# A change to a kernel

A Trainium2 kernel in raw Bass. Each change is traced through the code before it is run; then its result is given, and at the end why.

## The inputs

From the reference program:

~~~python
D_MODEL = 1024
BATCH = 1
SEQ = 256
DEPTH = 2
N_MIXERS = 2
N_POOL_GROUPS = 4
POOL_GROUP = D_MODEL // N_POOL_GROUPS
POOL_WINDOWS = (2, 4, 8, 16)
N_HEADS = 16
QK_NOPE = 64
QK_ROPE = 32
V_HEAD = 64
Q_LORA = D_MODEL // 4
KV_LORA = D_MODEL // 8
ROPE_THETA = 10000.0
D_FF = 11 * D_MODEL // 4
Q_BLOCK = 128
EPS = 1e-6
N_MOD = 9
N_POOL_LAYERS = (DEPTH + 1) // 2
N_MLA_LAYERS = DEPTH // 2
ATTN_SCALE = (QK_NOPE + QK_ROPE) ** -0.5
DEPTH_2 = 1
N_HEADS_A = 8
N_KV_HEADS_A = 2
HEAD_DIM_A = 64
IDX_HEADS = 8
IDX_DIM = 64
TOPK_MAX = 256
CONV_CH = 512
CONV_WIDTH = 31
N_MEM = 256
MEM_HEADS = 4
MEM_HEAD_DIM = 128
N_BRANCHES = 3
N_GROUPS = 4
EXPERTS_PER_GROUP = 8
N_EXPERTS = N_GROUPS * EXPERTS_PER_GROUP
TOP_K_INNER = 2
D_FF_EXPERT = 256
IN_COLS = sum(SPLIT_SIZES)
_drawn_inputs = setup_inputs
def setup_inputs(seed=0):
    out = dict(first_inputs(seed))
    for name, value in second_inputs(seed + 1).items():
        if name != "x":
            out[name + "_2"] = value
    return out
def setup_inputs(seed=0):
    import zlib
    import numpy as np
    out = dict(_drawn_inputs(seed))
    spreads = {}
    factors = {'pool_b': 2.883,
     'mla_q_norm': 4.269,
     'g_mix_2': 3.305,
     'b_gate_2': 8.0,
     'g_qa_2': 8.0,
     'g_ka_2': 8.0,
     'g_idx_k_2': 5.437,
     'conv_b_2': 8.0,
     'ln_g_2': 15.05,
     'ln_b_2': 37.712,
     'g_mem_2': 8.0,
     'g_qm_2': 8.0,
     'g_km_2': 8.0,
     'b_rg_2': 64.0,
     'b_re_2': 58.167,
     'g_ffn_2': 7.681}
    for name, (base, spread) in spreads.items():
        noise = np.random.default_rng([zlib.crc32(name.encode()), seed]).standard_normal(out[name].shape)
        drawn = base * np.exp(spread * noise) if base else spread * noise
        out[name] = __import__('jax').numpy.asarray(drawn.astype(out[name].dtype))
    for name, factor in factors.items():
        out[name] = (out[name] * factor).astype(out[name].dtype)
    return out
~~~

## The kernel

This version passes the check below. Parts that the changes do not touch are left out, as marked.

~~~python
from contextlib import ExitStack
import numpy as np
import concourse.bass as bass
from concourse import mybir
F32 = mybir.dt.float32
F32R = mybir.dt.float32r
I32 = mybir.dt.int32
AF = mybir.ActivationFunctionType
ALU = mybir.AluOpType
AX_X = mybir.AxisListType.X
P = 128
T = 2
S = 256
D = 1024
# ... lines 15 to 46 left out
    def put(self, *name):
        self.n += 1
        if name:
            self.same(*name)
        return 1
# ... lines 52 to 71 left out
        self.later, self.rate, self.after = Later(), 1.5, None
        self.holder = {}
    def wait_ge(self, sem, value):
        if value > self.top.get(sem.name, 0):
            self.e.wait_ge(sem, value)
            self.top[sem.name] = value
    def own(self):
        self.wait_ge(self.sem, self.values.n)
# ... lines 80 to 82 left out
        if bank in self.holder:
# ... lines 84 to 176 left out
def build(nc, I, out_ap):
    ctx = ExitStack()
    with ctx:
# ... lines 180 to 183 left out
        pe_done, act_done, dve_done = sem("pe_done"), sem("act_done"), sem("dve_done")
        tp, ta, tv = Values(), Values(), Values()
        PS = ctx.enter_context(nc.psum_tensor("banks", [P, 8, 512], F32))
# ... lines 187 to 195 left out
        G = [Gs[:, i, :] for i in range(3)]
# ... lines 197 to 207 left out
        st = sb("st", [P, 278])
# ... lines 209 to 221 left out
        def ypsum2(t):
            return PS[:, 2 * t:2 * t + 2, :].rearrange("p a b -> p (a b)")
# ... lines 224 to 236 left out
        xn = Arena()(T, D)
        xf = xn.rearrange("p a b -> p (a b)")
        XN_END = T * D
        dgx = [xn[:, 0, t * P:(t + 1) * P] for t in range(T)]
# ... lines 241 to 245 left out
        stk0, stk1, stk2 = G[2][0:8, 256:384], G[2][0:96, 0:128], G[2][0:48, 128:256]
# ... lines 247 to 261 left out
        mrow = xn
# ... lines 263 to 273 left out
        pT4 = [G[0][:, 0:512], G[0][:, 512:1024]]
# ... lines 275 to 293 left out
        gm = [G[1].rearrange("p (t n) -> p t n", t=T), ca]
        gc = QK.rearrange("p t a b -> p (t a b)")[:, 0:2048].rearrange("p (c t n) -> p c t n", c=2, t=T)
        yc = G[0].rearrange("p (k n) -> p k n", n=S)
        ht = G[2]
# ... lines 298 to 316 left out
        gx = xn
# ... lines 318 to 419 left out
        def tile_products(pe, u, kk, n, k, t, lhi, llo, ready, banks, s0, s1, cols=None):
# ... lines 421 to 437 left out
        def linear(pe, key, K, lhi, llo, ready, banks, first=True, last=True, mid=None, tiles=T, done=None,
                   by_tile=False, mid_k=None):
# ... lines 440 to 457 left out
        def linear_by_tile(pe, key, held, k0, K, lhi, llo, ready, banks, begin=True, mid=None, done=None,
                           mid_at=None):
# ... lines 460 to 535 left out
        def ada_end_dve(dve, a, b):
# ... lines 537 to 539 left out
            if kind == 2:
                g = G[s % 3][:, half * 512:half * 512 + 512]
                dve.wait_ge(loaded(f"G{s}"), 16)
# ... lines 543 to 629 left out
        def squares_act(act, dst, src, *name, junk=full[:, :, :].rearrange("p a b -> p (a b)")):
            act.own()
            act.e.activation(junk, src, AF.Square, accum_out=dst).then_inc(act_done, ta.put(*name))
        def diag_act(act, q, wait_x, **kw):
            for t in range(T):
                wait_x(t)
                squares_act(act, st[:, 4 + t:5 + t], x[:, t, :], "xsq", q, t, **kw)
# ... lines 637 to 705 left out
            if s:
                turn_pe(pe, s, KD, lambda t, k: x[:, t, k * P:(k + 1) * P],
                        lambda: pe.wait_ge(dve_done, tv("dg", s, 1)), bk=turn_banks(s), diag=True, last=("tf",))
        def pre_act(act, s):
            act.later.flush()
            if s:
                diag_act(act, s, lambda t: act.wait_ge(dve_done, tv("x", s - 1, t)))
                silu_table_act(act)
                v_act(act)
                scaled_act(act, s, KD, hh)
        def pre_dve(dve, s):
            dve.later.flush()
            if s:
                v_dve(dve)
                diag_dve(dve, s)
                dve.end = main_units
                split_low(dve, dve.unit_at)
                scaled_dve(dve, s, KD, hh, hl, *modulated(s), bk=turn_banks(s))
        def post_act(act, s, *name):
            act.wait_ge(loaded("sum4"), 16)
            act.e.activation(st[:, 258:259], sum4[:, 0:1], AF.Sqrt).then_inc(act_done, ta.put())
            act.wait_ge(pe_done, tp(*name))
            squares_act(act, st[:, 4:5], ypsum2(0), "sq", s, 0)
            act.wait_ge(dve_done, tv("mul", s, 1))
            squares_act(act, st[:, 5:6], ypsum2(1), "sq", s, 1)
            rstd_act(act, ("post", s), st[:, 4:6], D)
        def post_dve(dve, s, weight, *name):
            dve.wait_ge(pe_done, tp(*name))
            dve.own()
            dve.e.tensor_tensor(xn[:, 1, :], ypsum2(1), G[s % 3], ALU.mult).then_inc(dve_done, tv.put("mul", s, 1))
            dve.wait_ge(act_done, ta("sq", s, 0))
            dve.e.tensor_tensor(xn[:, 0, :], ypsum2(0), G[s % 3], ALU.mult).then_inc(dve_done, tv.put("mul", s, 0))
            dve.wait_ge(act_done, ta("sq", s, 1))
            update_dve(dve, s, weight)
        def update_dve(dve, s, weight):
            rstd_dve(dve, ("post", s), st[:, 6:8], st[:, 4:6], D, weight)
            dve.own()
            for t in range(T):
                dve.e.scalar_tensor_tensor(x[:, t, :], xn[:, t, :], st[:, 6 + t:7 + t], x[:, t, :], ALU.mult,
                                           ALU.add).then_inc(dve_done, tv.put("x", s, t))
        def modulated(q):
            return lambda k: ab[:, q, 0, k:k + 1], lambda k: ab[:, q, 1, k:k + 1]
        def edge_frees(pe, s):
            for t in range(T):
                for b in YB[t]:
                    pe.frees(b, dve_done, tv, "x", s, t)
        def y_frees(pe, *name):
            for t in range(T):
                for b in YB[t]:
                    pe.frees(b, dve_done, tv, *name)
        y_junk = AR[:, XN_END:XN_END + D]
        EDGE_BANKS = (4, 5, 6, 7)
        def edge_part(t, g):
            return full[:, g // 2, (g % 2) * 256:(g % 2) * 256 + 256].rearrange("p (k n) -> p k n", n=P)
        def edge_columns(buf, t, g):
            return buf[:, 2 * g:2 * g + 2, t * P:(t + 1) * P]
        def edge_turn_pe(pe, q, t):
            pe.wait_ge(dve_done, tv("dg", q, t))
            for g in range(4):
                b = EDGE_BANKS[g]
                pe.take(b)
                for k in (2 * g, 2 * g + 1):
                    mm = pe.e.matmul(PB[b][:, (k % 2) * P:(k % 2 + 1) * P], x[:, t, k * P:(k + 1) * P], dgx[t],
                                     start=True, stop=True)
                mm.then_inc(pe_done, tp.put("T", q, t, g))
                pe.frees(b, dve_done, tv, "tf", q, t, g)
        def edge_ready(pe, q):
            return lambda k, t: pe.wait_ge(dve_done, tv("tl", q, t, k // 2))
        def edge_pe(pe, s, q, key, banks, done):
            keep_busy(pe, EDGE_BANKS[3], 16)
            edge_turn_pe(pe, q, 0)
            linear_by_tile(pe, key, 4, 0, KD, lh, ll, edge_ready(pe, q), banks,
                           mid=lambda: edge_turn_pe(pe, q, 1), mid_at=3, done=done)
        def edge_act(act, s, q, key, silu, more=True):
            def high(t, g):
                act.wait_ge(dve_done, tv("tf", q, t, g))
                act.e.activation(edge_columns(hh, t, g), edge_part(t, g), AF.Copy).then_inc(
                    act_done, ta.put("th", q, t, g))
            def x_root(t):
                rstd_act(act, ("diag", q, t), st[:, 104 + t:105 + t], D, o=2 + t)
            act.wait_ge(loaded("sum4"), 16)
            act.e.activation(st[:, 258:259], sum4[:, 0:1], AF.Sqrt).then_inc(act_done, ta.put())
            for t in range(T):
# ... lines 789 to 797 stand in the diff
            squares_act(act, st[:, 105:106], x[:, 1, :], junk=xn[:, 1, :])
            x_root(1)
            for t in range(T):
                for g in range(2 - 2 * t, 4):
                    high(t, g)
                if t == 0 and silu:
                    silu_table_act(act)
            held_act(act, key, 4)
            if more:
                split_high(act, act.unit_at + NUNIT - 2)
        def edge_dve(dve, s, q, key, weight, scale, bias, more=True):
            def scaled(t, g):
                b = EDGE_BANKS[g]
                dve.wait_ge(pe_done, tp("T", q, t, g))
                dve.own()
                for k in (2 * g, 2 * g + 1):
                    dve.e.tensor_scalar(edge_part(t, g)[:, k % 2, :], PB[b][:, (k % 2) * P:(k % 2 + 1) * P], scale(k),
                                        bias(k), ALU.mult, ALU.add).then_inc(dve_done, tv.put())
                tv.same("tf", q, t, g)
            def low(t, g):
                dve.wait_ge(act_done, ta("th", q, t, g))
                dve.e.tensor_tensor(edge_columns(hl, t, g), edge_part(t, g), edge_columns(hh, t, g).bitcast(F32),
                                    ALU.subtract).then_inc(dve_done, tv.put("tl", q, t, g))
            def update(t):
                dve.own()
                dve.e.scalar_tensor_tensor(x[:, t, :], xn[:, t, :], st[:, 102 + t:103 + t], x[:, t, :], ALU.mult,
                                           ALU.add).then_inc(dve_done, tv.put("x", s, t))
            def x_rstd(t):
                rstd_dve(dve, ("diag", q, t), st[:, 106 + t:107 + t], st[:, 104 + t:105 + t], D, o=2 + t)
                dve.own()
# ... lines 828 to 835 stand in the diff
            y_gain(0)
            y_rstd(0)
            update(0)
            y_gain(1)
            x_rstd(0)
            y_rstd(1)
            scaled(0, 0)
            scaled(0, 1)
            low(0, 0)
            update(1)
            low(0, 1)
            scaled(0, 2)
            scaled(0, 3)
            low(0, 2)
            x_rstd(1)
            low(0, 3)
            scaled(1, 0)
            scaled(1, 1)
            low(1, 0)
            scaled(1, 2)
            low(1, 1)
            scaled(1, 3)
            low(1, 2)
            low(1, 3)
            held_dve(dve, key, 4)
            if more:
                split_low(dve, dve.unit_at + NUNIT - 2)
        def up_banks(b):
            return AB if b else (YB[0][0], YB[0][1])
        def ffn_pe(pe, q, nb, up, down, ready, between, tail=None, begun=False, edge=False):
            def spread(b):
                pe.wait_ge(dve_done, tv("ug", q, b, 1))
                pe.take(6)
                for f in range(2):
                    for t in range(T):
                        mm = pe.e.transpose(PB[6][:, f * S + t * P:f * S + (t + 1) * P],
                                            ug[b % 2][:, t, f * P:(f + 1) * P], ident[:, :])
                mm.then_inc(pe_done, tp.put("gT", q, b))
                pe.frees(6, dve_done, tv, "gl", q, b)
            def outp(b, mid=None):
                n = b % 2
                if edge and b == nb - 1:
                    linear_by_tile(pe, down(b), 2, 0, 2, lambda k, t: gT_h[n][:, k, t * P:(t + 1) * P],
                                   lambda k, t: gT_l[n][:, k, t * P:(t + 1) * P],
                                   lambda k, t: pe.wait_ge(dve_done, tv("gl", q, b)), YB, begin=False, done=("y", q))
                    return
                linear(pe, down(b), 2, lambda k, t: gT_h[n][:, k, t * P:(t + 1) * P],
                       lambda k, t: gT_l[n][:, k, t * P:(t + 1) * P],
                       lambda k, t: pe.wait_ge(dve_done, tv("gl", q, b)), YB, first=(b == 0), last=(b == nb - 1),
                       mid=mid, done=("out", q, b))
            for b in range(nb):
                hb = up_banks(b)
                if b or not begun:
                    linear(pe, up(b), KD, lh, ll, ready, [[hb[0]], [hb[1]]],
                           mid=(lambda b=b: spread(b - 1)) if b else None, done=("h", q, b))
                for t in range(T):
                    pe.frees(hb[t], dve_done, tv, "ug", q, b, t)
                if b:
                    outp(b - 1, mid=(lambda: spread(nb - 1)) if b == nb - 1 else None)
                between(b)
            if tail is not None:
                tail()
            outp(nb - 1)
        def ffn_act(act, q, nb, up, down, between, tail=None, begun=False, edge=False):
            def spread(b):
                act.wait_ge(pe_done, tp("gT", q, b))
                if b >= 2:
                    act.wait_ge(pe_done, tp("out", q, b - 2))
                act.e.activation(gT_h[b % 2][:, :, :], PB[6][:, :].rearrange("p (a b) -> p a b", b=S),
                                 AF.Copy).then_inc(act_done, ta.put("gh", q, b))
            for b in range(nb):
                if b or not begun:
                    units_act(act, up(b), KD, mid=(lambda b=b: spread(b - 1)) if b else None)
                    act.wait_ge(pe_done, tp("h", q, b))
                if b:
                    act.wait_ge(dve_done, tv("ug", q, b - 1, 1))
                for t in range(T):
                    if b == 0 and begun:
                        act.wait_ge(pe_done, tp("h", q, 0, t))
                    act.e.activation(sg[:, t, :], PB[up_banks(b)[t]][:, 0:256], AF.Silu).then_inc(
                        act_done, ta.put("silu", q, b, t))
# ... lines 917 to 1054 left out
        def start_act(act):
            act.wait_ge(pe_done, tp("cT"))
            act.e.activation(sc[:, :], PB[7][:, 0:8], AF.Silu).then_inc(act_done, ta.put("sc"))
            diag_act(act, 0, lambda t: act.wait_ge(loaded(f"x{t}"), 16), junk=x_junk)
# ... lines 1059 to 1100 left out
        def mem_norm_act(act):
            yield 0.5
            act.wait_ge(loaded("mem"), 16)
            squares_act(act, st[:, 8:9], mrow[:, 0, :], junk=mem_junk)
            yield 0.5
            squares_act(act, st[:, 9:10], mrow[:, 1, :], "memsq", junk=mem_junk)
# ... lines 1107 to 1414 left out
        MLA = Heads("mla", 16, 96, 64, lambda h, t: qrv[:, t, h, :], lambda h, t: krv[:, t, h, :], 1,
                    lambda c, h: vr[:, c, h * 64:(h + 1) * 64],
                    lambda t: xn[:, t, :].rearrange("p (h d) -> p h d", d=64), 96 ** -0.5, pr4, pT4, 1.6)
# ... lines 1418 to 1424 left out
        def xn_part(t, k):
            return xn[:, t, k * P:(k + 1) * P]
# ... lines 1427 to 1585 left out
        NORMS = {"ki": (lambda t: QK[:, t, 10:11, :], 1, 64, in_two(ht), st[:, 20:22], st[:, 22:24], 1.0),
                 "qa": (lambda t: QK[:, t, 0:10, :], 10, 64, (G[0], G[1]), st[:, 20:40], qa_rr, 0.125),
                 "qm": (lambda t: QM[:, t, :, :], 4, 128, in_two(G[0]), st[:, 108:116], qm_rr, 128 ** -0.5),
# ... lines 1589 to 2209 left out
        def route_act(act):
            act.e.activation(st[:, 258:259], sum4[:, 0:1], AF.Sqrt).then_inc(act_done, ta.put())
            for t in range(T):
                act.wait_ge(dve_done, tv("x", 6, t))
                squares_act(act, st[:, 4 + t:5 + t], x[:, t, :], "xsq", "moe", t)
# ... lines 2215 to 2566 left out
        def dense_dve(dve):
# ... lines 2568 to 2571 left out
            for t in range(T):
                dve.e.tensor_tensor(x[:, t, :], x[:, t, :], ypsum2(t), ALU.add).then_inc(
# ... lines 2574 to 2632 left out
        def gpsimd(e):
# ... lines 2634 to 2636 left out
            def gate_norm(s):
                load(f"G{s}", G[s % 3], I["norm_g"][s // 3, 2 * (s % 3) + 1:2 * (s % 3) + 2, :].to_broadcast([P, D]))
# ... lines 2639 to 2765 left out
~~~

## The check

Each version is built for the chip and then run in the instruction-level simulator with its race detector on. The run must end, and the outputs must be finite and agree with the reference within bounds. A version can fail by a data race, a semaphore race, a deadlock, NaN or inf, wrong values, a read of memory that it has not written, or a refusal by the build. The simulator fills memory that was never written with NaN and refuses most reads of bytes that still belong to an earlier tile. The race detector takes semaphore waits and drains, with what follows from them, as order. Queue order serves between TensorE's matmuls and transposes, except in the row-tile case below; on another engine it does not order a compute instruction's write after an earlier compute instruction's read, whatever the distance. It also counts as data races, when nothing orders them, two engines on one PSUM bank and 32-partition quadrant, reads included; two matmuls from different row tiles of one tiling mode into one bank and quadrant; and two Pool instructions in which different Q7 cores both read or both write the same 16 partitions, the cores being counted from each operand's start partition. A wait on an engine's compute instruction covers its earlier compute instructions. Most reads of SBUF or PSUM bytes last written under another tensor's name are refused, padding included.

## Change 1, to the kernel above

~~~diff
--- before.py
+++ after.py
@@ -789,9 +789,10 @@
                 act.wait_ge(pe_done, tp("y", s, t))
                 squares_act(act, st[:, 100 + t:101 + t], ypsum2(t), "sq", s, t, junk=y_junk)
                 rstd_act(act, ("post", s, t), st[:, 100 + t:101 + t], D, o=t)
-            act.wait_ge(dve_done, tv("x", s, 0))
-            squares_act(act, st[:, 104:105], x[:, 0, :], junk=xn[:, 0, :])
-            x_root(0)
+                if t == 0:
+                    act.wait_ge(dve_done, tv("x", s, 0))
+                    squares_act(act, st[:, 104:105], x[:, 0, :], junk=xn[:, 0, :])
+                    x_root(0)
             high(0, 0)
             high(0, 1)
             act.wait_ge(dve_done, tv("x", s, 1))
@@ -828,8 +829,7 @@
                 dve.e.tensor_scalar(dgx[t], ident[:, :], st[:, 106 + t:107 + t], None, ALU.mult).then_inc(
                     dve_done, tv.put("dg", q, t))
             def y_gain(t):
-                dve.wait_ge(act_done, ta("sq", s, t))
-                dve.own()
+                dve.wait_ge(pe_done, tp("y", s, t))
                 dve.e.tensor_tensor(xn[:, t, :], ypsum2(t), G[s % 3], ALU.mult).then_inc(dve_done, tv.put())
             def y_rstd(t):
                 rstd_dve(dve, ("post", s, t), st[:, 102 + t:103 + t], st[:, 100 + t:101 + t], D, weight, o=t)
~~~

### Trace

1. The hunks, in order.
   - Hunk one (`edge_act`): the block `act.wait_ge(dve_done, tv("x", s, 0))`, the squares of `x[:, 0, :]` into `st[:, 104:105]` with junk `xn[:, 0, :]`, and `x_root(0)` move into the `for t` loop under `if t == 0`. They now precede the wait on `tp("y", s, 1)` and the squares of `ypsum2(1)`.
   - Hunk two (`y_gain`): `dve.wait_ge(act_done, ta("sq", s, t))` and `dve.own()` go, and `dve.wait_ge(pe_done, tp("y", s, t))` comes in. It touches PSUM banks 2t and 2t+1, `xn[:, t, :]` and `G[s % 3]`.

2. ACT's new order is: wait y0, squares of `ypsum2(0)` into `st[:, 100:101]`, root post 0, wait x0, squares of x0 into `st[:, 104:105]`, root diag 0, wait y1, squares of `ypsum2(1)` into `st[:, 101:102]`, root post 1, `high(0, 0)`, `high(0, 1)`, wait x1.
   DVE's order is: `y_gain(0)`, `y_rstd(0)`, `update(0)`, `y_gain(1)`, `x_rstd(0)`, `y_rstd(1)`, `scaled(0, 0)`, and so on.

3. Can the earlier wait on x0 close a cycle? `update(0)` needs `y_gain(0)` and `y_rstd(0)`. Those need PE's y0 and ACT's post 0 root, and ACT issues that root before its wait on x0. `x_rstd(0)` needs diag 0, which follows x0. `y_rstd(1)` needs post 1, which follows PE's y1. PE finishes the y of the current mixer before `edge_turn_pe` waits on `dg`, as `edge_pe` comes after it by key and name. No cycle appears in the printed lines.

4. Does the moved junk write collide? ACT writes `xn[:, 0, :]` after waiting for `tv("x", s, 0)`. That increment belongs to `update(0)`, the last DVE reader of `xn[:, 0, :]`, and a wait on it covers the earlier `y_gain(0)` write. `y_gain(1)` writes row 1, at other bytes. The column 104 sum and the `o=2` scratch differ from column 101 and `o=1`. The move itself is therefore ordered by the wait that travels with it.

5. Does `y_gain(0)` have its data? `tp("y", s, 0)` is the same name ACT waits on before reading `ypsum2(0)`, so both banks 0 and 1 hold finished sums. The operands are one PSUM tensor and one SBUF tensor, which is legal for VectorE. The gain load `G{s}` was waited on by neither version here, so the change leaves that matter alone.

6. What now separates the two readers of `ypsum2(0)`? ACT runs `act.wait_ge(pe_done, tp("y", s, t))` and then `squares_act(act, st[:, 100 + t:101 + t], ypsum2(t), ...)`, reading banks 0 and 1 on 128 partitions. DVE runs `dve.wait_ge(pe_done, tp("y", s, t))` and then the `tensor_tensor` over `ypsum2(t)`, the same banks and all four quadrants. Both become ready on the same PE increment.
   The first wait between the engines after that is in `y_rstd(0)`, whose `rstd_dve` takes the `post` result, and it is issued after `y_gain(0)`. In the other direction ACT waits on x0 only after its squares. Neither read therefore precedes the other.

7. Are two reads harmless? The Trainium skill's PSUM page says that two engines on one bank and quadrant collide with reads included: ScalarE reading against VectorE reading raises `PSUM_COLLISION` and returns wrong data. The check counts the same pair as a race. The removed `ta("sq", s, t)` wait was what kept them apart, and `post_act`/`post_dve` still alternate through `sq` and `mul` for this reason.

8. The same question for t=1, banks 2 and 3. DVE reaches `y_gain(1)` after `update(0)`. ACT, released by that same x0, does the x0 squares and root and then the `ypsum2(1)` squares. DVE's wait is on PE's y1 only, and ACT's also. ACT does not wait on `y_gain(1)`, and DVE does not wait on `sq` 1 before it. This pair is unordered too, even where timing tends to stagger it.

9. The lost `dve.own()` may also remove same-engine ordering of the `xn` write against earlier DVE accesses of those bytes. Some of the previous users of `xn` lie in left-out lines, so that part stays open and is not needed.

10. Weighing: there is no deadlock, and no stale operand is shown. The certain fault is the unordered ACT and DVE reads of banks 0 and 1 at the first edge, followed by banks 2 and 3. Both start from one PE increment, so the overlap is likely in time as well. The forecast is a data race reported as a PSUM bank conflict.

Verdict before the run: it fails with a data race (chance of passing: 4 in 100).

### Result

The version failed with a data race.

~~~text
PsumBankConflict: PSUM bank conflict (core 0): Activation READ(banks) and the earlier DVE READ(banks) both use PSUM bank 0, partitions 0-31, and nothing orders them: the earlier instruction is DVE instruction #519 and engine Activation is only synchronized with DVE instructions through #517.
Prior Instruction I-14314 : DVE TensorTensor wait:S[pe_done]>=218 out=[dt.float32@arena_set:[[10816, 128], [1, 1024]]] in=[dt.float32@banks_set:[[4096, 128], [1, 1024]], dt.float32@Gs_set+2048:[[3072, 128], [1, 1024]]] op=AluOpType.mult  update:S[dve_done]++1
Current Instruction I-10763 : ACT Activation wait:S[act_done]>=264 out=[dt.float32@arena_set+2048:[[10816, 128], [1, 1024]], dt.float32@st_set+100:[[278, 128], [1, 1]]] in=[dt.float32@banks_set:[[4096, 128], [1, 1024]], 0, 1, 0] func=ActivationFunctionType.Square  update:S[act_done]++1
~~~

## Trying a fix

Step 6 found it: DVE #519, behind only `pe_done` 218, reads bank 0 unordered with the ACT squares; ACT knows DVE through #517. Restoring the `sq` wait in `y_gain` covers both tiles. Step 9's lost `dve.own()` returns too, as `xn` and `G` likely need it.

~~~diff
--- before.py
+++ after.py
@@ -831,4 +831,6 @@
             def y_gain(t):
                 dve.wait_ge(pe_done, tp("y", s, t))
+                dve.wait_ge(act_done, ta("sq", s, t))
+                dve.own()
                 dve.e.tensor_tensor(xn[:, t, :], ypsum2(t), G[s % 3], ALU.mult).then_inc(dve_done, tv.put())
             def y_rstd(t):
~~~

The multiply now follows the squares of the same tile, so banks 2t and 2t+1 have one reader at a time, and the own wait orders earlier DVE accesses. ACT issues `sq` 0 before its wait on x0, and `sq` 1 needs only x0 and PE's y1, so no cycle closes. The moved x0 block stays. The remaining risk is scratch or a dependence in left-out lines of `rstd_act` or PE, which seems small. Chance of passing: 91 in 100.

The patched version passed the check.

The pass confirms that the `sq` wait removes the bank conflict. It was not run on a chip. The wait cures the fault for both tiles. It gives up hunk two: the `pe_done` wait that stays is already implied by `sq`. Hunk one stays. Restoring `dve.own()` rested on left-out lines, and no run tested it alone. The forecast's "needs only x0 and PE's y1" is false: `squares_act` also begins with `act.own()`, a wait on earlier ACT instructions alone, which closes no cycle.

## Why change 1 failed

The deciding rule is in the check, and the Trainium skill's PSUM page agrees: ScalarE and VectorE may not overlap in one bank and quadrant, even when both read. Before the change, `dve.wait_ge(act_done, ta("sq", s, t))` in `y_gain` protected both tiles by holding the gain multiply until the squares were complete. A chip would be harmed whenever the reads overlap, which is likely here since both are released by one PE increment; not run.

The trace in hindsight. The forecast was right. Steps 6 and 7 decided it, and the message confirms the t=0 pair.

Step 8's second pair, banks 2 and 3, is not in the message, but the printed waits support it. The patched version does not have it, because `y_gain(1)` waits for `sq` of tile 1.

Step 9's doubt about the lost `dve.own()` stays unsettled: the patched version has the call back, and no run left it out with the `sq` wait in place. Step 3's PE order ("by key and name") and step 4's `o=2` scratch rested on left-out lines. The patched version keeps the moved x0 block, so under the check that move is sound.

To carry over. When a change swaps a VectorE wait on ScalarE for a wait on the matmul that ScalarE also waits on, check whether both then read the same PSUM bank and quadrant. Two reads need an order there too, in one direction or the other for each tile.
